# A change to a kernel

A Trainium2 kernel in raw Bass. Each change is traced through the code before it is run; then its result is given, and at the end why.

## The inputs

From the reference program:

~~~python
D_MODEL = 1024
BATCH = 1
SEQ = 512
DEPTH = 1
CTX_LEN = 256
GRID_W = 64
D_MIX = D_MODEL
RW_WIDTH = D_MIX // 2
RW_HEAD = 64
RW_HEADS = RW_WIDTH // RW_HEAD
DECAY_LORA = 64
AAA_LORA = 64
MLA_WIDTH = D_MIX - RW_WIDTH
MLA_HEADS = 8
QK_NOPE = 64
QK_ROPE = 32
QK_DIM = QK_NOPE + QK_ROPE
V_HEAD = MLA_WIDTH // MLA_HEADS
Q_LORA = 384
KV_LORA = 256
AXIS_DIM = QK_ROPE // 2
ROPE_THETA = 10000.0
Q_BLOCK = 128
NORM_EPS = 1e-6
LNX_EPS = 64e-5
ATTN_SCALE = QK_DIM ** -0.5
N_SHIFT = 3 * RW_WIDTH + 2 * DECAY_LORA + 2 * AAA_LORA
MLA_LAT = Q_LORA + KV_LORA + QK_ROPE
D_IN = N_SHIFT + RW_WIDTH + MLA_LAT + MLA_WIDTH
SPLITS = (N_SHIFT, N_SHIFT + RW_WIDTH, N_SHIFT + RW_WIDTH + MLA_LAT)
DEPTH_2 = 4
N_MIXERS = 3
HEAD_DIM = 64
MIX_WIDTH = D_MODEL
A_HEADS = 16
A_KV_HEADS = 4
A_GROUP = A_HEADS // A_KV_HEADS
A_IN = A_HEADS * HEAD_DIM + 2 * A_KV_HEADS * HEAD_DIM + MIX_WIDTH
B_HEADS = MIX_WIDTH // HEAD_DIM
WIN_H = 8
WIN_W = 16
C_HEADS = MIX_WIDTH // (2 * HEAD_DIM)
def setup_inputs(seed=0):
    out = dict(first_inputs(seed))
    for name, value in second_inputs(seed + 1).items():
        if name != "x":
            out[name + "_2"] = value
    return out
def setup_inputs(seed=0):
    import zlib
    import numpy as np
    out = dict(_drawn_inputs(seed))
    spreads = {}
    factors = {'ada_b': 3.98,
     'norm_g': 3.642,
     'rw_w2': 8.0,
     'rw_a0': 8.0,
     'rw_kk': 7.687,
     'rw_ka': 8.0,
     'rw_lnx_g': 8.0,
     'rw_lnx_b': 8.0,
     'mla_q_norm_g': 8.0,
     'mla_kv_norm_g': 8.0,
     'mla_w_uq': 4.961,
     'norm_g_2': 8.0,
     'ada_b_2': 7.901,
     'a_q_g_2': 8.0,
     'a_k_g_2': 8.0,
     'b_q_g_2': 8.0,
     'b_k_g_2': 8.0,
     'b_rpb_2': 8.0,
     'c_q_g_2': 8.0,
     'c_k_g_2': 8.0,
     'c_lam_q1_2': 64.0,
     'c_lam_k1_2': 64.0,
     'c_lam_q2_2': 7.788,
     'c_lam_k2_2': 22.007,
     'c_subln_g_2': 8.0}
    for name, (base, spread) in spreads.items():
        noise = np.random.default_rng([zlib.crc32(name.encode()), seed]).standard_normal(out[name].shape)
        drawn = base * np.exp(spread * noise) if base else spread * noise
        out[name] = jnp.asarray(drawn.astype(out[name].dtype))
    for name, factor in factors.items():
        out[name] = (out[name] * factor).astype(out[name].dtype)
    return out
~~~

## The kernel

This version passes the check below. Parts that the changes do not touch are left out, as marked.

~~~python
import math
from dataclasses import dataclass
from contextlib import ExitStack, contextmanager
import numpy as np
import concourse.bass as bass
from concourse import mybir
F32 = mybir.dt.float32
ALU = mybir.AluOpType
ACT = mybir.ActivationFunctionType
AX = mybir.AxisListType.X
P = 128
D = 1024
KT = D // P
SEQ, CTX = 512, 256
XT, CT = SEQ // P, CTX // P
NT = XT + CT
TOK = SEQ + CTX
# ... lines 18 to 46 left out
MASKS = ["up", "low", "up_i", "low_i"] + [f"up{m}" for m in LEVELS] + [f"low{m}" for m in LEVELS] + ["eye"]
def shape_masks():
    s, t = np.meshgrid(np.arange(CH), np.arange(CH), indexing="ij")
    out = {"up": s < t, "low": s > t, "up_i": s <= t, "low_i": s >= t, "eye": s == t}
# ... lines 51 to 74 left out
    both = np.stack([c, s]).reshape(2, NT, P, 4 * n)
# ... lines 76 to 96 left out
    def tick(self, n=1):
        self.count += n
        return self.sem, n
    def now(self):
        return self.sem, self.count
    def at(self, n):
        return self.sem, self.base + n
# ... lines 104 to 109 left out
        self.through = []
# ... lines 111 to 148 left out
        self.psum = self.stack.enter_context(nc.psum_tensor("psum", [P, 8 * 512], F32))
# ... lines 150 to 156 left out
    def bank(self, i, n=1):
        return self.psum[:, 512 * i:512 * (i + n)]
# ... lines 159 to 183 left out
def init_stage(pr):
# ... lines 185 to 190 left out
    with pr.stage() as (block, local):
        @block.sync
        def _(sync):
            sync.dma_start(pr.par[:, :], a["params"]).then_inc(*params_loaded.tick(16))
            sync.dma_start(pr.eye[:, :], a["eye"]).then_inc(*eye_loaded.tick(16))
# ... lines 196 to 226 left out
    last = {}
# ... lines 228 to 236 left out
        last[v] = done
# ... lines 238 to 244 left out
def mod_operands(pr, dve, silu_w, pick, block, step, chunks=1):
    dve.memset(silu_w[:, :, :], 0.0).then_inc(*step.tick())
    dve.reduce_sum(pick[:, :], pr.eye[:, :].rearrange("p (j c) -> p c j", j=4)[:, 0:2 * chunks, :], AX)
# ... lines 248 to 252 left out
    at = 2 * (chunks - 1 - c)
# ... lines 254 to 262 left out
        last = pe.matmul(ps[:, n * f:n * f + n], rows[:, P * f:P * f + P], pick[:, :], start=True, stop=True)
# ... lines 264 to 269 left out
def begin_stage(pr, out_t, bias_col, g_col):
# ... lines 271 to 275 left out
    with pr.stage() as (block, local):
# ... lines 277 to 286 left out
        def _(pe):
            def flip(i):
# ... lines 289 to 292 left out
                for f in range(KT):
                    last = pe.transpose(pr.bank(2 * (i % 2), 2)[:, P * f:P * f + P],
                                        xn[:, i % 2, P * f:P * f + P], pr.eye[:, :])
# ... lines 296 to 415 left out
def layer_in_stage(pr, layer, kind, ctx_out, q_t, k_t, v_s, z_s, follow=None):
# ... lines 417 to 450 left out
    with pr.stage() as (block, local):
# ... lines 452 to 454 left out
        at = 2 * WCOLS + (2 * NT * 64 if rope else 2 * 64)
# ... lines 456 to 507 left out
        parts = follow(local, entry) if follow else None
        taken = []
        @block.tensor
        def _(pe):
            def turn(i):
# ... lines 513 to 517 left out
                for b in range(4):
                    last = pe.transpose(pr.bank(j % 2)[:, P * b:P * b + P],
                                        rot[:, j % 2, P * b:P * b + P], pr.eye[:, :])
# ... lines 521 to 908 left out
def pair_attention(pr, local, pairs, next_mod, spare=None, entry=None):
    (scored, maxed, exped, filled, taken_a, taken_v, summed, scaled, mixed, finished, operands) = (
        pr.counter(s) for s in (
            "at_scored", "at_maxed", "at_exped", "at_turned", "at_moved_a", "at_moved_v", "at_chained", "at_weighted",
            "at_mixed", "at_stored", "mod_operands"))
    units, groups = pair_units(pairs)
    n = len(units)
    TURN, OUT = pr.bank(6), pr.bank(7)
# ... lines 917 to 919 left out
        at = (c + 1) * n // 7
        mod_rows_at[at - 1 if units[at]["last"] else at] = c
    gates_at = {i + 2: u["group"] for i, u in enumerate(units) if u["last"]}
    rows_at = {i + 2: c for i, c in mod_rows_at.items()}
    row_steps = sorted(rows_at)
    mod_cols_at = max(mod_rows_at, default=-4) + 1
    def kts(i):
        return units[i]["keys"] // P
    def parts(i):
        return kts(i) // 2
# ... lines 930 to 940 left out
    if spare is None:
        prob = local("prob", [P, 3, 2, TOK])
        prob_t = entry.free[:, 0:24 * P].rearrange("p (u x q) -> p u x q", u=2, x=12)
    else:
        flat = pr.h_t[:, :, :].rearrange("p k t -> p (k t)")
        prob = flat[:, 0:6 * TOK].rearrange("p (u m k) -> p u m k", u=3, m=2)
        prob_t = spare[:, 0:24 * P].rearrange("p (u x q) -> p u x q", u=2, x=12)
# ... lines 948 to 960 left out
    def turn_bank(i, g):
        return TURN if g == 2 or parts(i) == 1 else pr.bank(place(i, 1) + g)
# ... lines 963 to 967 left out
    def tensor(pe, part):
        def do_score(i):
            keys = units[i]["keys"] if i < n else 0
            for m in range(2):
                if 2 * i + m >= 3:
                    pe.wait_ge(*exped.at(min(2 * i + m - 2, 2 * n)))
# ... lines 974 to 996 left out
        def do_turn(i):
            pe.wait_ge(*exped.at(2 * i + 2))
            for g in range(parts(i)):
                if entry and i == 0 and turn_bank(i, g) is TURN:
                    entry.all_places(pe)
                if (i, g) in in_turn and in_turn.index((i, g)):
                    pe.wait_ge(*taken(*in_turn[in_turn.index((i, g)) - 1]))
                    if mod_cols_at >= 0 and i == mod_cols_at + 1:
                        pe.wait_ge(*columns_out.at(1))
                for x in range(4):
                    kt, m = 2 * g + x // 2, x % 2
                    last = pe.transpose(turn_bank(i, g)[:, P * x:P * x + P],
                                        prob[:, i % 3, m, P * kt:P * kt + P], pr.eye[:, :])
                last.then_inc(*filled.tick())
        def do_mix(i):
# ... lines 1012 to 1014 left out
            for kt in range(kts(i)):
                if kt % 2 == 0:
                    pe.wait_ge(*taken(i, kt // 2))
                for m in range(2):
                    last = pe.matmul(OUT[64 * m:64 * m + 64, P * col:P * col + P], units[i]["v"][m][kt],
                                     prob_t[:, i % 2, 2 * kt + m, :], start=(kt == 0), stop=(kt == kts(i) - 1))
            last.then_inc(*mixed.tick())
        def turn_gate(i):
# ... lines 1023 to 1025 left out
            for x, z in enumerate(zs):
                m, at = divmod(x, len(zs) // 2)
                last = pe.transpose(beside(i, m)[:, P * at:P * at + P], z, pr.eye[:, :])
# ... lines 1029 to 1044 left out
        for i in range(-1, n + 1):
            if 0 <= i < n:
                do_turn(i)
            if i >= 1:
                do_mix(i - 1)
            if i == mod_cols_at:
                pe.wait_ge(*maxed.at(2 * max(rows_at) + 2))
                pe.wait_ge(*taken(*[x for x in in_turn if x[0] <= i][-1]))
                mod_columns(pe, TURN[:, 0:48], mod_rows, pick).then_inc(*operands.tick())
            if i + 2 < n or i + 2 in gates_at:
                do_score(i + 2)
    def scalar(act, part):
# ... lines 1057 to 1064 left out
        def do_exp(i, m):
# ... lines 1066 to 1069 left out
            if i >= 3:
                act.wait_ge(*filled.at(filled_at[i - 3, parts(i - 3) - 1]))
            act.activation(prob[:, i % 3, m, 0:keys], score(i, m, 0, keys), ACT.Exp, bias=neg_max[:, i % 4, m:m + 1],
                           accum_out=total[:, i % 4, m:m + 1]).then_inc(*exped.tick())
        def take_turned(i, g):
            act.wait_ge(*filled.at(filled_at[i, g]))
            if i >= 2:
                act.wait_ge(*mixed.at(i - 1))
            act.activation(prob_t[:, i % 2, 4 * g:4 * g + 4, :], halves(turn_bank(i, g)), ACT.Copy)\
                .then_inc(*taken_a.tick())
# ... lines 1080 to 1083 left out
        for i in range(n):
            take_turned(i, 0)
            if i + 1 < n:
                do_exp(i + 1, 0)
            if parts(i) > 2:
                take_turned(i, 2)
            if i + 1 < n:
                do_exp(i + 1, 1)
            if i == mod_cols_at:
                act.wait_ge(*operands.at(3))
                act.activation(pr.mod_sums[:, :, :].rearrange("p (c f) v -> p c f v", c=6),
                               TURN[:, 0:48].rearrange("p (f c v) -> p c f v", c=6, v=2), ACT.Copy)\
# ... lines 1096 to 1099 left out
    def vector(dve, part, beside_second=None):
# ... lines 1101 to 1109 left out
        def do_inverse(i):
            dve.wait_ge(*exped.at(2 * i + 2))
# ... lines 1112 to 1114 left out
        def take_turned(i, g):
            dve.wait_ge(*filled.at(filled_at[i, g]))
            if i >= 2:
                dve.wait_ge(*mixed.at(i - 1))
            dve.tensor_copy(prob_t[:, i % 2, 4 * g:4 * g + 4, :], halves(turn_bank(i, g))).then_inc(*taken_v.tick())
        def finish(group):
# ... lines 1121 to 1123 left out
            dve.tensor_tensor(groups[group]["dst"], OUT[:, 0:width], gate_t[:, 0:width], ALU.mult)\
# ... lines 1125 to 1129 left out
        for i in range(n + 1):
# ... lines 1131 to 1134 left out
            if i < n and parts(i) > 1:
                take_turned(i, 1)
# ... lines 1137 to 1160 left out
        parts = pair_attention(pr, local, pairs, next_mod, spare)
# ... lines 1162 to 1210 left out
def window_attention_stage(pr, q_t, k_t, v_s, z_s):
    (scored, biased, maxed, exped, filled, emptied, summed, scaled, mixed, finished, operands) = (
        pr.counter(s) for s in (
            "at_scored", "at_weighted", "at_maxed", "at_exped", "at_turned", "at_moved_a", "at_chained", "at_combined",
            "at_mixed", "at_stored", "mod_operands"))
# ... lines 1216 to 1219 left out
    prob_t = scratch[:, 3 * D:5 * D].rearrange("p (u x q) -> p u x q", u=2, x=8)
# ... lines 1221 to 1228 left out
    SPARE, OUT = pr.bank(6), pr.bank(7)
# ... lines 1230 to 1232 left out
    def kts(i):
        return units[i]["keys"] // P
    def parts(i):
        return -(-2 * kts(i) // 4)
    fills = {}
    for i in steps:
        for g in range(parts(i) if 0 <= i < n else 0):
            fills["probs", i, g] = len(fills) + 1
        if 1 <= i and units[i - 1]["last"]:
            fills["gate", units[i - 1]["group"]] = len(fills) + 1
        if i == mod_cols_at:
            fills["mod_cols"] = len(fills) + 1
# ... lines 1245 to 1248 left out
    spare_users = sorted(at for what, at in fills.items() if what[0] == "gate" or what == "mod_cols")
    def before(at):
        return emptied.at(max((x for x in spare_users if x < at), default=0))
    final_unit = {table_of(i): i for i in range(first_x, n)}
    with pr.stage() as (block, local):
        prob, prob2 = local("prob", [P, 3, 2 * CTX]), local("second_prob", [P, 2, 2 * CTX])
# ... lines 1255 to 1269 left out
        def prob_of(i, m):
            return prob2[:, i % 2, :] if m else prob[:, i % 3, :]
        @block.tensor
        def _(pe):
            def do_score(i):
                if i >= 3:
                    pe.wait_ge(*emptied.at(fills["probs", i - 3, parts(i - 3) - 1]))
# ... lines 1277 to 1291 left out
            def do_turn(i):
                pe.wait_ge(*exped.at(2 * i + 2))
                for g in range(parts(i)):
                    for x in range(4):
                        kt, m = 2 * g + x // 2, x % 2
                        last = pe.transpose(turned(i, g)[:, P * x:P * x + P], prob_of(i, m)[:, P * kt:P * kt + P],
                                            pr.eye[:, :])
                    last.then_inc(*filled.tick())
            def do_mix(i):
# ... lines 1301 to 1305 left out
                for kt in range(kts(i)):
                    if kt % 2 == 0:
                        pe.wait_ge(*emptied.at(fills["probs", i, kt // 2]))
                    for m in range(2):
                        last = pe.matmul(OUT[64 * m:64 * m + 64, P * col:P * col + P], units[i]["v"][m][kt],
                                         prob_t[:, i % 2, 2 * kt + m, :], start=(kt == 0), stop=(kt == kts(i) - 1))
                last.then_inc(*mixed.tick())
            def do_gate(group):
                at = fills["gate", group]
                pe.wait_ge(*scaled.at(groups[group]["last"] + 1))
                pe.wait_ge(*before(at))
                for x, z in enumerate(groups[group]["z"]):
                    last = pe.transpose(SPARE[:, P * x:P * x + P], z, pr.eye[:, :])
                last.then_inc(*filled.tick())
            for i in steps:
                if 0 <= i < n:
                    do_turn(i)
# ... lines 1323 to 1326 left out
                if i == mod_cols_at:
                    pe.wait_ge(*maxed.at(2 * max(rows_at) + 2))
                    pe.wait_ge(*before(fills["mod_cols"]))
                    mod_columns(pe, SPARE[:, 0:48], mod_rows, pick).then_inc(*filled.tick())
# ... lines 1331 to 1333 left out
        def _(act):
            def do_exp(i, m):
                act.wait_ge(*maxed.at(2 * i + m + 1))
                old = i - 2 if m else i - 3
                if old >= 0:
                    act.wait_ge(*filled.at(fills["probs", old, parts(old) - 1]))
                act.activation(prob_of(i, m)[:, 0:units[i]["keys"]], score(i, m), ACT.Exp, bias=neg_max[:, i % 4, m:m + 1],
                               accum_out=total[:, i % 4, m:m + 1]).then_inc(*exped.tick())
            def take_turned(i, g):
                act.wait_ge(*filled.at(fills["probs", i, g]))
                if i >= 2:
                    act.wait_ge(*mixed.at(i - 1))
                act.activation(prob_t[:, i % 2, 4 * g:4 * g + 4, :], turned(i, g).rearrange("p (x q) -> p x q", q=P),
                               ACT.Copy).then_inc(*emptied.tick())
            def take_gate(group):
                act.wait_ge(*filled.at(fills["gate", group]))
# ... lines 1350 to 1352 left out
                act.activation(gate_t[:, 0:width], SPARE[:, 0:width], ACT.Copy).then_inc(*emptied.tick())
            for i in range(-2, n + 1):
                if 0 <= i < n:
                    for g in range(parts(i)):
                        take_turned(i, g)
                if 1 <= i and units[i - 1]["last"]:
                    take_gate(units[i - 1]["group"])
                if i == mod_cols_at:
                    act.wait_ge(*filled.at(fills["mod_cols"]))
                    act.activation(pr.mod_sums[:, :, :].rearrange("p (c f) v -> p c f v", c=6),
                                   SPARE[:, 0:48].rearrange("p (f c v) -> p c f v", c=6, v=2), ACT.Copy)\
                        .then_inc(*emptied.tick())
# ... lines 1365 to 1368 left out
        def _(dve):
# ... lines 1370 to 1381 left out
            def do_inverse(i):
                dve.wait_ge(*exped.at(2 * i + 2))
# ... lines 1384 to 1386 left out
            def finish(group):
                dve.wait_ge(*mixed.at(groups[group]["last"] + 1))
                dve.wait_ge(*emptied.at(fills["gate", group]))
                width, shape = P * len(groups[group]["z"]), groups[group]["shape"]
                dve.tensor_tensor(groups[group]["dst"], shape(OUT[:, 0:width]), shape(gate_t[:, 0:width]), ALU.mult)\
# ... lines 1392 to 1459 left out
def layer_out_stage(pr, m_t):
    projected, gated, added, spread, gates_copied, stored = (pr.counter(s) for s in (
        "out_projected", "out_gated", "out_added", "gate_spread", "gates_copied", "stored"))
    with pr.stage() as (block, local):
# ... lines 1464 to 1466 left out
        def _(pe):
            for f in range(KT):
                col = pr.modulation[:, 16 + f, 0:1]
                last = pe.matmul(pr.bank(0, 2)[:, P * f:P * f + P], col.broadcast_to([P, P]), pr.eye[:, :],
# ... lines 1471 to 1515 left out
def out_norm_stage(pr, tiles, m_t, bias_col, g_col, next_units, columns=False, ctx_2=False):
# ... lines 1517 to 1529 left out
    with pr.stage() as (block, local):
# ... lines 1531 to 1545 left out
        def _(pe):
            def flip(j):
# ... lines 1548 to 1553 left out
                for f in range(KT):
                    last = pe.transpose(pr.bank(2 * (j % 2), 2)[:, P * f:P * f + P],
                                        xn[:, j % 2, P * f:P * f + P], pr.eye[:, :])
                last.then_inc(*flipped.tick())
            for v in range(gates):
                for f in range(KT):
                    col = pr.modulation[:, 16 + f, v:v + 1]
                    last = pe.matmul(pr.bank(2 * v, 2)[:, P * f:P * f + P], col.broadcast_to([P, P]),
                                     pr.eye[:, :], start=True, stop=True)
# ... lines 1563 to 1768 left out
        at = 2 * NC * CH + NC * HEAD + XC * HEAD
# ... lines 1770 to 1821 left out
        at = P * ((2 * q + row) % 4)
# ... lines 1823 to 2075 left out
        at = 5 * big + small * i
        b[name] = work[:, at:at + small].rearrange("p (d c t) -> p d c t", d=2, c=XC)
    at = 0
# ... lines 2079 to 2084 left out
def rwkv_prepare_stage(pr, p, us, lora, ones, b, lnx, gate_s, mix_t, latent):
# ... lines 2086 to 2132 left out
    with pr.stage() as (block, local):
# ... lines 2134 to 2227 left out
        def _(pe):
# ... lines 2229 to 2249 left out
            def spread_norms():
                pe.wait_ge(*rooted.at(1))
                for t in range(NT):
                    for h in range(2):
                        lhs = norm[:, 2 * t + h:2 * t + h + 1].broadcast_to([P, 64])
                        out = pr.bank(2 + t // 4)[64 * h:64 * h + 64, P * (t % 4):P * (t % 4) + P]
                        last = pe.matmul(out, lhs, pr.eye[:, :], start=True, stop=True)
# ... lines 2257 to 2264 left out
            def turn(x):
# ... lines 2266 to 2270 left out
                for f in range(width[units[x][0]] // P):
                    last = pe.transpose(turn_bank(x)[:, P * f:P * f + P], rows[:, x % 2, P * f:P * f + P], pr.eye[:, :])
# ... lines 2273 to 2291 left out
            def turn_y():
                pe.wait_ge(*y_ready.at(1))
                for c in range(XC):
                    for h in range(2):
                        s = slice(64 * h, 64 * h + 64)
                        last = pe.matmul(y_ps[s, CH * c:CH * c + CH], b["y"][s, 0, c, :], pr.eye[s, s],
                                         start=True, stop=True)
                last.then_inc(*y_turned.tick())
            def turn_v():
                pe.wait_ge(*exp_done.at(4))
                for c in range(NC):
                    at = CH * (c % XC)
                    for h in range(2):
                        s = slice(64 * h, 64 * h + 64)
                        last = pe.matmul((v_x_ps if c < XC else v_c_ps)[s, at:at + CH],
                                         v[s, col_of(c):col_of(c) + CH], pr.eye[s, s], start=True, stop=True)
# ... lines 2308 to 2434 left out
def rwkv_core_stage(pr, p, masks, b):
# ... lines 2436 to 2443 left out
    for d in range(2):
        up = "up" if d == 0 else "low"
        for seg, chunks in enumerate((range(XC), range(XC, NC))):
# ... lines 2447 to 2452 left out
            jobs.append(("kt", d, chunks, b["k_f"], None, None, b["k_tok"]))
    v_jobs = [i for i, j in enumerate(jobs) if j[5] is not None]
    a_jobs = [i for i, j in enumerate(jobs) if j[5] is None]
    eye = masks[:, MASKS.index("eye"), :]
# ... lines 2457 to 2468 left out
    orders = [order_of(0), order_of(1)]
    def nth(n, d):
        return 2 * n + d + 1
    with pr.stage() as (block, local):
# ... lines 2473 to 2485 left out
        W, S, Y, U = 0, 2, 4, 6
        X, B = 6, 4
        @block.tensor
        def _(pe):
            for i, job in enumerate(jobs):
# ... lines 2491 to 2493 left out
                for n, c in enumerate(chunks):
                    cols = slice(col_of(c), col_of(c) + CH)
                    for h in range(2):
                        s = slice(64 * h, 64 * h + 64)
                        rhs = pr.eye[s, s] if right is None else right[s, d, cols]
# ... lines 2499 to 2562 left out
            def to_state_begun(n, d):
                if n == NC - 1:
                    return
                for s in halves:
                    pe.matmul(scan_ps(S, d)[s], pr.eye[s, s], state_of(n, d, s), start=True, stop=False)
# ... lines 2568 to 2619 left out
        def _(dve):
            for i in v_jobs:
# ... lines 2622 to 2626 left out
                if name == "nt":
# ... lines 2628 to 2635 left out
                    dve.tensor_tensor(t, t, wide(single(eye, 1 - d), 1, len(chunks)), ALU.add).then_inc(*begun.tick())
# ... lines 2637 to 2696 left out
        def _(pool):
            for d in range(2):
                t = b["inv_t"][:, d, :, :].rearrange("p c (s two) -> p c s two", two=2)[:, :, :, d]
                pool.tensor_copy(t, wide(single(eye, d), 1, NC)).then_inc(*identity.tick())
# ... lines 2701 to 2735 left out
        pair_attention_stage(pr, pairs, next_mod=True, spare=kept)
def mla_heads_stage(pr, latent, q_t, k_t, v_s, mix_t, b, lnx, gate_s):
# ... lines 2738 to 2749 left out
    with pr.stage() as (block, local):
# ... lines 2751 to 2776 left out
        def _(pe):
            def turn(i):
# ... lines 2779 to 2783 left out
                for h in range(MH):
                    last = pe.transpose(pr.bank(4 + h // 4)[0:QK, P * (h % 4):P * (h % 4) + P],
                                        rows[:, i % 2, h, :], pr.eye[:, :])
                last.then_inc(*turned.tick())
            for i, (kind, t) in enumerate(units):
# ... lines 2789 to 2804 left out
                if i == 2:
                    pe.wait_ge(*y_ready.at(1))
                    for c in range(XC):
                        for h in range(2):
                            s = slice(64 * h, 64 * h + 64)
                            last_y = pe.matmul(pr.bank(6)[s, CH * c:CH * c + CH], y[s, c, :], pr.eye[s, s],
# ... lines 2811 to 2943 left out
                v_s = ibuf("v", [P, NT, 256 if kind == "A" else D])
                if kind == "A":
                    heads = grouped_pairs(pr, ctx_out, q_t, k_t, v_s, z_s)
                    layer_in_stage(pr, i, kind, ctx_out, q_t, k_t, v_s, z_s, follow=lambda local, entry: pair_attention(
                        pr, local, heads, next_mod=ctx_out, entry=entry))
                else:
                    layer_in_stage(pr, i, kind, ctx_out, q_t, k_t, v_s, z_s)
                if kind == "A":
                    if ctx_out:
                        out_and_norm(i, q_t)
                    else:
                        layer_out_stage(pr, q_t)
                elif kind == "B":
                    window_attention_stage(pr, q_t, k_t, v_s, z_s)
                    out_and_norm(i, q_t)
                else:
                    o_s = pr.h_t[:, :, :].rearrange("p k t -> p (k t)").rearrange("p (t n) -> p t n", t=NT)
                    diff_attention_stage(pr, i, diff_units(q_t, k_t, v_s), o_s, z_s, q_t)
                    out_and_norm(i, q_t)
def diff_units(q_t, k_t, v_s):
    units = []
    for queries in (range(XT, NT), range(XT)):
        keys = range(NT) if queries[0] < XT else range(XT, NT)
        kc = slice(P * keys[0], P * (keys[-1] + 1))
        for t in queries:
            for h in range(8):
                units.append(dict(tile=t, head=h, keys=P * len(keys),
                                  q=[q_t[64 * m:64 * m + 64, h, P * t:P * t + P] for m in range(2)],
                                  k=[k_t[64 * m:64 * m + 64, h, kc] for m in range(2)],
                                  v=[v_s[:, k, P * h:P * h + P] for k in keys]))
    return units
def diff_attention_stage(pr, layer, units, o_s, z_s, m_t):
    (scored, maxed, exped, filled, emptied, inverted, ratioed, combined, mixed, stored, operands) = (
        pr.counter(s) for s in (
            "at_scored", "at_maxed", "at_exped", "at_turned", "at_moved_a", "at_chained", "at_weighted", "at_combined",
            "at_mixed", "at_stored", "mod_operands"))
    squared, summed, rooted, gained, normed, pool_chained, gain_loaded = (pr.counter(s) for s in (
        "sub_squared", "sub_summed", "sub_rooted", "sub_gated", "sub_chained", "sub_pool_chained", "sub_loaded"))
    gated, gated_v, turned, moved = (pr.counter(s) for s in ("out_gated", "out_moved_v", "out_turned", "out_moved_a"))
    n = len(units)
    order = [u["tile"] for u in units if u["head"] == 0]
    TURN, OUT = pr.bank(6), pr.bank(7)
    steps = range(-2, n + 1)
    mod_rows_at = {8 * c + 6: c for c in range(6)}
    mod_cols_at = max(mod_rows_at, default=-4) + 1
    down = 2.0 ** -40
    init = 0.8 - 0.6 * math.exp(-0.3 * layer)
    def kts(i):
        return units[i]["keys"] // P
    def parts(i):
        return -(-kts(i) // 4)
    fills = {}
    for i in steps:
        for g in range(parts(i) if 0 <= i < n else 0):
            fills["probs", i, g] = len(fills) + 1
        if i in mod_rows_at:
            fills["mod_rows", mod_rows_at[i]] = len(fills) + 1
        if i == mod_cols_at:
            fills["mod_cols"] = len(fills) + 1
    def half_done(i):
        return i // 4 if 0 <= i < n and i % 4 == 3 else None
    def summed_at(x):
        return summed.at(4 * (x // 2) + 1 + x % 2)
    with pr.stage() as (block, local):
        prob, prob2 = local("prob", [P, 3, TOK]), local("second_prob", [P, 2, TOK])
        prob_t = local("prob_t", [P, 2, NT, P])
        neg_max = local("neg_max", [P, 4, 2])
        total = local("total", [P, 4, 2])
        inv = local("inv_total", [P, 4, 2])
        ratio = local("ratio", [P, 4, 2])
        neg_lam = local("neg_lam", [P, 1])
        mod_rows = local("mod_rows", [P, WCOLS])
        square = local("square", [P, WCOLS])
        silu_w, pick = local("silu_wide", [P, KT, 42]), local("pick_rows", [P, 12])
        gain = local("subln_gain", [P, 1])
        sums = local("sums", [P, 2, 8])
        keep = local("in_range", [P, 2, 8])
        half = local("minus_half", [P, 8])
        root = local("root", [P, 2, 8])
        def score(i, m, a=0, b=TOK):
# ... lines 3024 to 3030 stand in the diff
            return x[:, t, P * a:P * b].rearrange("p (h f) -> p h f", f=P)
        @block.tensor
        def _(pe):
            def do_score(i):
                keys = units[i]["keys"]
                for m in range(2):
                    if 2 * i + m >= 3:
                        pe.wait_ge(*exped.at(2 * i + m - 2))
                for a in range(0, keys, 256):
                    for m in range(2):
                        last = pe.matmul(score(i, m, a, a + 256), units[i]["q"][m], units[i]["k"][m][:, a:a + 256],
# ... lines 3042 to 3057 stand in the diff
                for kt in range(kts(i)):
                    if kt % 4 == 0:
                        pe.wait_ge(*emptied.at(fills["probs", i, kt // 4]))
                    last = pe.matmul(out_ps(i), prob_t[:, i % 2, kt, :], units[i]["v"][kt],
                                     start=(kt == 0), stop=(kt == kts(i) - 1))
                last.then_inc(*mixed.tick())
            for i in steps:
                here = 0 <= i < n
# ... lines 3066 to 3076 stand in the diff
                    pe.wait_ge(*emptied.at(at - 1))
                    pe.wait_ge(*operands.at(2))
                    mod_row_sums(pe, TURN, silu_w, w, mod_rows_at[i], 6).then_inc(*filled.tick())
                    pr.weights.release(filled.at(at))
                if i == mod_cols_at:
                    pe.wait_ge(*emptied.at(fills["mod_cols"] - 1))
                    mod_columns(pe, TURN[:, 0:48], mod_rows, pick).then_inc(*filled.tick())
            for j, t in enumerate(order):
                pe.wait_ge(*gated.at(min(2 * j + 2, 2 * NT - 1)))
                if j == NT - 1:
                    pe.wait_ge(*gated_v.at(1))
                if j >= 3:
                    pe.wait_ge(*moved.at(j - 2))
                for f in range(KT):
                    last = pe.transpose(product_ps(j)[:, P * f:P * f + P], z_s[:, t, P * f:P * f + P], pr.eye[:, :])
                last.then_inc(*turned.tick())
        @block.scalar
        def _(act):
            def do_exp(i, m):
                keys = units[i]["keys"]
                act.wait_ge(*maxed.at(2 * i + m + 1))
                if m == 0 and i >= 3:
                    act.wait_ge(*filled.at(fills["probs", i - 3, parts(i - 3) - 1]))
                if m == 1 and i >= 2:
                    act.wait_ge(*combined.at(i - 1))
                dst = prob2[:, i % 2, 0:keys] if m else prob[:, i % 3, 0:keys]
                act.activation(dst, score(i, m, 0, keys), ACT.Exp, bias=neg_max[:, i % 4, m:m + 1],
                               accum_out=total[:, i % 4, m:m + 1]).then_inc(*exped.tick())
            def take_turned(i, g):
                act.wait_ge(*filled.at(fills["probs", i, g]))
# ... lines 3107 to 3113 stand in the diff
                act.activation(o_s[:, units[i]["tile"], P * units[i]["head"]:P * units[i]["head"] + P], out_ps(i),
                               ACT.Copy, scale=inv[:, i % 4, 0:1]).then_inc(*stored.tick())
                x = half_done(i)
                if x is not None:
                    act.wait_ge(*stored.at(i + 1))
                    if x:
                        act.wait_ge(*summed_at(x - 1))
                    act.activation(square[:, :], o_s[:, order[x // 2], WCOLS * (x % 2):WCOLS * (x % 2) + WCOLS],
                                   ACT.Square, scale=down).then_inc(*squared.tick())
            for i in steps:
                here = 0 <= i < n
                if 0 <= i + 1 < n:
                    do_exp(i + 1, 1)
                if here:
                    take_turned(i, 0)
                if i + 2 < n:
                    do_exp(i + 2, 0)
                if here and parts(i) > 1:
                    take_turned(i, 1)
                if i >= 1:
                    take_out(i - 1)
                if i == mod_cols_at:
                    act.wait_ge(*filled.at(fills["mod_cols"]))
                    act.activation(pr.mod_sums[:, :, :].rearrange("p (c f) v -> p c f v", c=6),
                                   TURN[:, 0:48].rearrange("p (f c v) -> p c f v", c=6, v=2), ACT.Copy)\
                        .then_inc(*emptied.tick())
            act.wait_ge(*gained.at(1))
            for j, t in enumerate(order):
                act.wait_ge(*turned.at(j + 1))
                act.activation(m_t[:, :, P * t:P * t + P], product_ps(j).rearrange("p (f t) -> p f t", f=KT), ACT.Copy,
                               scale=gain[:, 0:1])\
                    .then_inc(*moved.tick())
        @block.vector
        def _(dve):
            def do_max(i, m):
                keys = units[i]["keys"]
                dve.wait_ge(*scored.at(2 * i + m + 1))
                dve.tensor_reduce(neg_max[:, i % 4, m:m + 1], score(i, m, 0, keys), AX, ALU.max, negate=True)\
                    .then_inc(*maxed.tick())
            def do_inverse(i):
                dve.wait_ge(*exped.at(2 * i + 2))
                if i >= 4:
                    dve.wait_ge(*stored.at(i - 3))
                dve.reciprocal(inv[:, i % 4, :], total[:, i % 4, :]).then_inc(*inverted.tick())
            def combine(i):
                keys = units[i]["keys"]
                p0, p1 = prob[:, i % 3, 0:keys], prob2[:, i % 2, 0:keys]
                dve.wait_ge(*ratioed.at(2 * i + 2))
                dve.scalar_tensor_tensor(p0, p1, ratio[:, i % 4, 1:2], p0, ALU.mult, ALU.add)\
                    .then_inc(*combined.tick())
            def sum_squares(x):
                j, at = x // 2, 4 * (x % 2)
                dve.wait_ge(*squared.at(x + 1))
                if j >= 2:
                    dve.wait_ge(*rooted.at(2 * j - 2))
                dve.reduce_sum(sums[:, j % 2, at:at + 4], square[:, :].rearrange("p (h f) -> p h f", h=4), AX)\
                    .then_inc(*summed.tick())
                if at:
                    dve.wait_ge(*summed.at(4 * j + 2))
                    dve.tensor_scalar(keep[:, j % 2, :], sums[:, j % 2, :], 2.0 ** 48, down, ALU.is_lt, ALU.mult)\
                        .then_inc(*summed.tick())
                    dve.wait_ge(*summed.at(4 * j + 3))
                    dve.tensor_scalar(sums[:, j % 2, :], sums[:, j % 2, :], 1.0 / P, EPS * down * down, ALU.mult,
                                      ALU.add).then_inc(*summed.tick())
            mod_operands(pr, dve, silu_w, pick, 1, operands, 6)
            for i in steps:
                if 0 <= i + 1 < n:
                    do_inverse(i + 1)
                if i + 2 < n:
                    do_max(i + 2, 0)
                    do_max(i + 2, 1)
                if 0 <= i + 1 < n:
                    combine(i + 1)
                if half_done(i - 2) is not None:
                    sum_squares(half_done(i - 2))
                if i in mod_rows_at:
                    c = mod_rows_at[i]
                    dve.wait_ge(*filled.at(fills["mod_rows", c]))
                    mod_take(dve, mod_rows[:, :], TURN, c, emptied.at(fills["mod_rows", max(c - 1, 0)]))\
                        .then_inc(*emptied.tick())
            j = len(order) - 1
            sum_squares(2 * j + 1)
            dve.wait_ge(*rooted.at(2 * j + 2))
            o, z = by_head(o_s, order[j], 0, 5), by_head(z_s, order[j], 0, 5)
            dve.tensor_tensor(o, o, wide(root[:, j % 2, 0:5], 2, P), ALU.mult).then_inc(*combined.tick())
            dve.wait_ge(*combined.at(n + 1))
            dve.tensor_tensor(z, z, o, ALU.mult).then_inc(*gated_v.tick())
        @block.gpsimd
        def _(pool):
            steps_done = [0]
            def link(ins):
                steps_done[0] += 1
                ins.then_inc(*pool_chained.tick())
                pool.wait_ge(*pool_chained.at(steps_done[0]))
            def do_ratio(i):
                pool.wait_ge(*inverted.at(i + 1))
                if i >= 4:
                    pool.wait_ge(*combined.at(i - 3))
                pool.tensor_scalar(ratio[:, i % 4, 0:1], inv[:, i % 4, 1:2], neg_lam[:, 0:1], -1e27, ALU.mult, ALU.max)\
                    .then_inc(*ratioed.tick())
                pool.wait_ge(*ratioed.at(2 * i + 1))
                pool.tensor_tensor(ratio[:, i % 4, 1:2], ratio[:, i % 4, 0:1], total[:, i % 4, 0:1], ALU.mult)\
# ... lines 3216 to 3256 left out
def build(nc, args, out):
    pr = Program(nc, args, out)
    a = args
    pr.X = pr.keep("x_tiles", [P, NT, D])
    pr.h_t = pr.keep("h_t", [P, KT, TOK])
    pr.par = pr.keep("params", [P, NPARAM])
    pr.eye = pr.keep("eye", [P, P])
    pr.silu_c = pr.keep("silu_c", [P, 32])
    pr.mu_self = pr.keep("mu_self", [P, SHIFT_TILES])
    pr.half_w0a0 = pr.keep("half_w0a0", [P, 16])
    pr.one_ka = pr.keep("one_ka", [P, 4])
    pr.ones = pr.keep("ones_column", [P, 2])
    pr.mod_sums = pr.keep("mod_sums", [P, 24, 2])
    pr.modulation = pr.keep("modulation", [P, 24, 2])
    pr.norm_scale = pr.keep("norm_scale", [P, 8, 2])
    pr.lam = pr.keep("lam", [P, 8])
    pr.rpb_pad = nc.dram_tensor("rpb_pad", [16 * 15 * P], F32)
    pr.x_aside = nc.dram_tensor("x_aside", [P, NT * D], F32)
    pr.rpb_wide = nc.dram_tensor("rpb_wide", [16 * 15 * QCOLS * SPAN], F32)
    pr.weights = Weights(pr)
# ... lines 3277 to 3303 left out
def kernel(**inputs):
# ... lines 3305 to 3311 left out
    arrays["eye"] = np.eye(P, dtype=np.float32)
# ... lines 3313 to 3315 left out
    args = {n: nc.dram_tensor(f"in_{n}_dram", a.shape, mybir.dt.from_np(a.dtype), kind="ExternalInput").ap()
            for n, a in arrays.items()}
    out = nc.dram_tensor("out_dram", (SEQ, D), F32, kind="ExternalOutput").ap()
    build(nc, args, out)
    r = _run(nc, [{f"in_{n}_dram": a for n, a in arrays.items()}], core_ids=[0])
    return r.results[0]["out_dram"].reshape(1, SEQ, D)
~~~

## The check

Each version is built for the chip and then run in the instruction-level simulator with its race detector on. The run must end, and the outputs must be finite and agree with the reference within bounds. A version can fail by a data race, a semaphore race, a deadlock, NaN or inf, wrong values, a read of memory that it has not written, or a refusal by the build. The simulator fills memory that was never written with NaN and refuses most reads of bytes that still belong to an earlier tile.

## Change 1, to the kernel above

~~~diff
--- before.py
+++ after.py
@@ -3024,7 +3024,9 @@
             slot = (2 * i + m) % 3
             return pr.bank(2 * slot, 2)[:, a:b]
         def out_ps(i):
-            return OUT[:, P * (i % 4):P * (i % 4) + P]
+            return OUT[:, 2 * P + P * (i % 2):3 * P + P * (i % 2)]
+        def turned_ps(g):
+            return OUT[:, 0:2 * P] if g else TURN
         def product_ps(j):
             return pr.bank(2 * (j % 3), 2)
         def by_head(x, t, a=0, b=8):
@@ -3042,16 +3044,18 @@
                                          start=True, stop=True)
                         if a + 256 == keys:
                             last.then_inc(*scored.tick())
-            def do_turn(i, g):
-                if g == 0:
-                    pe.wait_ge(*combined.at(i + 1))
-                at = fills["probs", i, g]
-                if at > 1:
-                    pe.wait_ge(*emptied.at(at - 1))
-                for kt in range(4 * g, min(4 * g + 4, kts(i))):
-                    last = pe.transpose(TURN[:, P * (kt - 4 * g):P * (kt - 4 * g) + P],
-                                        prob[:, i % 3, P * kt:P * kt + P], pr.eye[:, :])
-                last.then_inc(*filled.tick())
+            def do_turn(i):
+                pe.wait_ge(*combined.at(i + 1))
+                for g in range(parts(i)):
+                    before = max((at for what, at in fills.items()
+                                  if at < fills["probs", i, g] and (what[0] == "probs" and what[2] == 1) == (g == 1)),
+                                 default=0)
+                    if before:
+                        pe.wait_ge(*emptied.at(before))
+                    for x, kt in enumerate(range(4 * g, min(4 * g + 4, kts(i)))):
+                        last = pe.transpose(turned_ps(g)[:, P * x:P * x + P], prob[:, i % 3, P * kt:P * kt + P],
+                                            pr.eye[:, :])
+                    last.then_inc(*filled.tick())
             def do_mix(i):
                 if i:
                     pe.wait_ge(*stored.at(i))
@@ -3066,11 +3070,9 @@
                 if i + 2 < n:
                     do_score(i + 2)
                 if here:
-                    do_turn(i, 0)
+                    do_turn(i)
                 if i >= 1:
                     do_mix(i - 1)
-                if here and parts(i) > 1:
-                    do_turn(i, 1)
                 if i in mod_rows_at:
                     w = pr.weights.get(pe)
                     at = fills["mod_rows", mod_rows_at[i]]
@@ -3107,7 +3109,7 @@
                 if i >= 2:
                     act.wait_ge(*mixed.at(i - 1))
                 a, b = 4 * g, min(4 * g + 4, kts(i))
-                act.activation(prob_t[:, i % 2, a:b, :], TURN[:, 0:P * (b - a)].rearrange("p (x q) -> p x q", q=P),
+                act.activation(prob_t[:, i % 2, a:b, :], turned_ps(g)[:, 0:P * (b - a)].rearrange("p (x q) -> p x q", q=P),
                                ACT.Copy).then_inc(*emptied.tick())
             def take_out(i):
                 act.wait_ge(*mixed.at(i + 1))
~~~

### Trace

1. The diff, hunk by hunk.
 - Names: `out_ps(i)` shrinks from four 128-column slots of `OUT` (bank 7) to two, at columns 256 to 511. The new `turned_ps(g)` gives `TURN` (bank 6) for g=0 and `OUT[:, 0:2 * P]` for g=1.
 - `do_turn(i)` now does every part in one call. It waits on `combined`, then on `emptied` at the previous fill of the same kind (g=1, or all others), and transposes into `turned_ps(g)`.
 - PE loop: both parts are turned before `do_mix(i - 1)`; previously g=1 came after it.
 - ACT `take_turned` reads `turned_ps(g)`.

2. Shapes. `diff_units` puts 2 context tiles x 8 heads first: units 0 to 15 have keys 256, `kts`=2, `parts`=1. Units 16 to 47 have keys 768, `kts`=6, `parts`=2, so n=48. For g=1, kt is 4 and 5, so x is 0 and 1: columns 0 to 255 of bank 7, 1 KiB. `out_ps` covers 256 to 383 or 384 to 511. The regions are disjoint in bytes and both lie in bank 7. Transposes and matmuls write PSUM and ACT reads it, so the operands are legal.

3. Does the `max` generator trip on the string key "mod_cols"? `what[0]` is then "m", the `and` stops before `what[2]`, and it counts in the g=0 class. The keys ("mod_rows", c) stop there too. This place is clean.

4. Does the `emptied` numbering survive two fills in flight? For unit 16 the fills are k and k+1. ACT empties (16,0) and then (16,1) in program order. At a mod_rows step such as 22, the fill numbered `at` waits for `emptied.at(at - 1)`, which is probs (22,1), so DVE's increment comes after ACT's. The next turn, (23,0), has `before` equal to that mod_rows fill and waits for DVE. ACT can increment for unit 23 only after that fill, so a threshold keeps one meaning. At i=47, mod_cols waits for (47,1). No semaphore fault appears.

5. Can a cycle form? PE step i waits for `combined.at(i+1)`, which DVE does in its step i-1 from `exped` 2i+2; ACT does that exp first in step i-1. The (i,1) turn waits for ACT's take of (i-1,1), which needs the fill from PE step i-1 and `mixed` at i-2, done in PE step i-2. `do_mix(i-1)` waits for `stored.at(i-1)`, from ACT step i-1. `mod_row_sums` waits for (i,1), which ACT takes after `do_exp(i+2, 0)`; that needs scores issued earlier in PE step i. Every edge points to earlier work, so the printed order does not deadlock.

6. Are bytes reused too early? `prob_t` slot i%2: ACT waits for `mixed.at(i - 1)`, so unit i-2 has been mixed. `out_ps` slot i%2: `do_mix(i)` waits for `stored.at(i)`, so units up to i-1 have been read. The g=1 columns wait for the take of (i-1,1). By bytes, these places close.

7. Does anything still keep bank 7 to one engine at a time? The Trainium skill's PSUM page states that TensorE writing while ScalarE reads the same bank x quadrant is a collision even at disjoint columns, and that software must guard by bank. Before the change, bank 7 had only `do_mix` writes and `take_out` reads. `if i: pe.wait_ge(*stored.at(i))` ordered every mix after the previous read, although four slots would have allowed more slack. The diff adds two accesses to the bank.

8. First new pair: PE transposes (i,1) against ACT `take_out(i - 2)`. At i=16, PE step 15 issued `do_mix(14)`. ACT step 15 runs exp(16,1), take (15,0), exp(17,0), `take_out(14)`, the last waiting for `mixed.at(15)`. PE step 16 waits as follows:
 - `do_score(18)`: `exped` 34 and 35, that is exp(16,1) and exp(17,0), both ahead of `take_out(14)` on ACT.
 - `combined.at(17)`: combine(16), through `ratioed`, `inverted` and `exped` 34; `do_inverse(16)` asks only for `stored.at(13)`.
 - g=0: `emptied` at (15,0), again ahead of `take_out(14)`.
 - g=1: no earlier g=1 fill exists, so `before` is 0 and nothing is awaited.
 None of these implies `stored` 15. The transposes may write bank 7, columns 0 to 255, while ACT reads unit 14's output from columns 256 to 383. All 128 partitions take part, so the quadrants coincide.

9. A middle trip, i=30: g=1 waits for the take of (29,1). ACT issues `take_out(28)` just after that take, so the wait does not cover it. The last trip, i=47, has the same shape with `take_out(45)`. DVE's `sum_squares` waits on `squared` for older units only, so no indirect edge supplies `stored`.

10. Second new pair: PE `do_mix(i - 1)` against ACT's take of (i,1). At i=16, PE increments `filled` for (16,1) and goes on to `do_mix(15)`, whose printed waits are `stored.at(15)` and `emptied` at probs (15,0), both satisfied by ACT work that precedes the take of (16,1). ACT reads columns 0 to 255 once `filled` arrives. The mix writes columns 384 to 511 of the same bank, and neither waits for the other. At i=17 the waits are `stored.at(16)` and the takes of unit 16; the take of (17,1) again stays free. In the old order g=1 used bank 6 and this pair did not exist.

11. Do accumulation bits suffer? The transposes of (i,1) finish in PE program order before `do_mix(i-1)` begins with `start=(kt == 0)`, and no transpose falls inside a mix group. The start clears bits and not data, so the turned values survive. No value fault arises without the collision.

12. Weighing: the pool lines left out could matter only through `ratioed`, which `combine` awaits; the printed waits do not lead to `stored` 15, and the second pair does not depend on pool at all. Steps 8 and 10 give unordered PE writes and ACT reads in bank 7 for unit 16 onwards, on every schedule as far as ordering goes. The forecast is a race report on a PSUM bank conflict, ahead of any wrong value.

Verdict before the run: it fails with a data race (chance of passing: 6 in 100).

### Result

The version failed with a data race.

~~~text
PsumBankConflict: PSUM bank conflict (core 0): PE WRITE(psum) and the earlier Activation READ(psum) both use PSUM bank 7, partitions 0-31, and nothing orders them: the earlier instruction is Activation instruction #1376 and engine PE is only synchronized with Activation instructions through #1375.
Prior Instruction I-25284 : ACT Activation wait:S[at_mixed]>=127 out=[dt.float32@h_t_set+5888:[[6144, 128], [1, 128]]] in=[dt.float32@psum_set+3840:[[4096, 128], [1, 128]], 0, dt.float32@inv_total_20_set+4:[[8, 128], [1, 1]], 0] func=ActivationFunctionType.Copy  update:S[at_stored]++1
Current Instruction I-24187 :  PE Matmult out=[dt.float32@psum_set+3584:[[4096, 128], [1, 128]]] in=[dt.float32@eye_set:[[128, 128], [1, 128]], dt.float32@prob_20_set+1280:[[2304, 128], [1, 128]]] start_tensor_calc=True stop_tensor_calc=True is_transpose=True tile_size=(128, 128) tile_position=(0, 0) 
~~~

## Trying a fix

Step 8 found this pair: Activation #1376 is `take_out(14)` reading bank 7 at 3840, and I-24187 is the unit-16 transpose at 3584. That transpose needs `stored.at(i - 1)`. Step 10's pair remains too: `do_mix(i - 1)` needs `emptied` at fill (i,1).

~~~diff
--- before.py
+++ after.py
@@ -3051,4 +3051,6 @@
                                   if at < fills["probs", i, g] and (what[0] == "probs" and what[2] == 1) == (g == 1)),
                                  default=0)
+                    if g:
+                        pe.wait_ge(*stored.at(i - 1))
                     if before:
                         pe.wait_ge(*emptied.at(before))
@@ -3073,4 +3075,6 @@
                     do_turn(i)
                 if i >= 1:
+                    if here and parts(i) > 1:
+                        pe.wait_ge(*emptied.at(fills["probs", i, 1]))
                     do_mix(i - 1)
                 if i in mod_rows_at:
~~~

Bank 7 now alternates: `take_out(i - 2)`, transposes (i,1), the ACT take, `do_mix(i - 1)`, `take_out(i - 1)`. The risk is a cycle, since the mix now awaits an ACT take behind `do_exp(i + 2, 0)`. That exp needs scores issued earlier in PE step i and the DVE maximum, which precedes DVE waits on later outputs. The take itself needs only `mixed.at(i - 1)`. Left-out pool waits are a small remaining risk; both turns still precede the mix. Chance of passing: 88 in 100.

The patched version passed the check.

The run confirms that the two waits satisfy the check; the patched version was not run on a chip. They cure the fault. Neither wait was tested alone. Given up are the overlap of the (i,1) transposes with `take_out(i - 2)` and that of `do_mix(i - 1)` with ACT's take of (i,1), and for i up to 45 that mix also follows `do_exp(i + 2, 0)`. The forecast's "needs only `mixed.at(i - 1)`" is false: `take_turned` first waits for `filled` at that fill.

## Why change 1 failed

The deciding rule, in the check's message and the Trainium skill's PSUM page, goes by bank and quadrant, so disjoint columns do not help. Before the change g=1 stayed in `TURN`, and `stored.at(i)` ordered each mix after the previous read of bank 7. A chip could be harmed when the two overlap in time: the skill page measures a collision error and wrong read data for TensorE writes against ScalarE reads.

The trace in hindsight. Step 8 decided it, with the right waits. Two statements do not hold as written. Step 3: "mod_cols" is the last fill, so `at < fills["probs", i, g]` already rejects it and it counts in neither class; the place is still clean. Step 12 is too wide: left-out pool lines "could matter only through `ratioed`"; `sum_squares` also waits for `rooted`, whose increments are not printed, once j is 2, first for x=4 at DVE step 21. For i=30 and i=47, step 9's "no indirect edge supplies `stored`" therefore also rests on lines left out. Unit 16 is untouched by this. The failing run settles that no unseen line ordered PE after `stored` 15. The later trips of step 9 and the second pair of step 10 were not run to a report. The patched version orders both kinds of pair while g=1 stays in bank 7, and it passed; no run shows whether the second pair would be reported without its own wait.

To carry over. When a change moves a PSUM tile into a bank that another tile uses, check for every new access by PE, ACT or DVE that semaphores order it against the other engines' accesses to the same bank and 32-partition quadrant, disjoint columns included.
